# A change to a kernel

A Trainium2 kernel in raw Bass. Each change is traced through the code before it is run; then its result is given, and at the end why.

## The inputs

From the reference program:

~~~python
D_MODEL = 1024
BATCH = 1
SEQ = 256
DEPTH = 2
GRID_W = 64
CTX_LEN = 256
N_EVEN = (DEPTH + 1) // 2
N_ODD = DEPTH // 2
N_MOD = 6
A_HEAD_DIM = 64
A_WIDTH = D_MODEL // 2
A_HEADS = A_WIDTH // A_HEAD_DIM
DECAY_RANK = 64
ICLR_RANK = 64
GATE_RANK = 128
DECAY_SCALE = math.exp(-0.5)
GN_EPS = 64e-5
A_PROJ = 3 * A_WIDTH + 2 * DECAY_RANK + 2 * ICLR_RANK + GATE_RANK
A_SPLITS = (A_WIDTH, 2 * A_WIDTH, 3 * A_WIDTH,
            3 * A_WIDTH + DECAY_RANK, 3 * A_WIDTH + 2 * DECAY_RANK,
            3 * A_WIDTH + 2 * DECAY_RANK + ICLR_RANK, 3 * A_WIDTH + 2 * DECAY_RANK + 2 * ICLR_RANK)
B_WIDTH = D_MODEL // 2
B_BLOCK_DIM = 64
B_BLOCKS = B_WIDTH // B_BLOCK_DIM
CONV_W = 4
LRU_C = 8.0
EVEN_PROJ = A_PROJ + 2 * B_WIDTH
EVEN_MIX = A_WIDTH + B_WIDTH
C_QK_DIM = 64
C_V_DIM = 2 * C_QK_DIM
C_HEADS = D_MODEL // C_V_DIM
C_WIDTH = C_HEADS * C_V_DIM
Q_BLOCK = 128
ROPE_BASE = 10000.0
N_KEYS = 128
N_EXPERTS = N_KEYS * N_KEYS
PEER_HEADS = 8
PEER_QDIM = 256
~~~

The reference program's inputs, by name, type and shape:

~~~text
x: float32 [1, 256, 1024]
c: float32 [1, 1024]
ctx: float32 [1, 256, 1024]
c_ctx: float32 [1024]
w_mod: float32 [2, 1024, 6144]
b_mod: float32 [2, 6144]
even_w_in: float32 [1, 1024, 2944]
even_mu: float32 [1, 1920]
even_w_out: float32 [1, 1024, 1024]
rwkv_w0: float32 [1, 2, 512]
rwkv_w_up: float32 [1, 2, 64, 512]
rwkv_a0: float32 [1, 2, 512]
rwkv_a_up: float32 [1, 2, 64, 512]
rwkv_g_up: float32 [1, 128, 512]
rwkv_k_k: float32 [1, 512]
rwkv_k_a: float32 [1, 512]
rwkv_r_k: float32 [1, 8, 64]
rwkv_ln_w: float32 [1, 512]
rwkv_ln_b: float32 [1, 512]
lru_conv_w: float32 [1, 4, 512]
lru_conv_b: float32 [1, 512]
lru_wa: float32 [1, 2, 8, 64, 64]
lru_ba: float32 [1, 2, 512]
lru_wx: float32 [1, 2, 8, 64, 64]
lru_bx: float32 [1, 2, 512]
lru_lam: float32 [1, 2, 512]
attn_w_qkv: float32 [1, 1024, 3072]
attn_q_g: float32 [1, 64]
attn_k_g: float32 [1, 64]
attn_lam_q1: float32 [1, 64]
attn_lam_k1: float32 [1, 64]
attn_lam_q2: float32 [1, 64]
attn_lam_k2: float32 [1, 64]
attn_sub_g: float32 [1, 128]
attn_w_o: float32 [1, 1024, 1024]
peer_w_q: float32 [2, 1024, 2048]
peer_keys: float32 [2, 2, 128, 128]
peer_u: float32 [2, 16384, 1024]
peer_v: float32 [2, 16384, 1024]
~~~

## The kernel

This version passes the check below. Parts that the changes do not touch are left out, as marked.

~~~python
import math
from contextlib import ExitStack
import numpy as np
import concourse.bass as bass
from concourse import mybir
F32 = mybir.dt.float32
U32 = mybir.dt.uint32
ALU = mybir.AluOpType
ACT = mybir.ActivationFunctionType
AX = mybir.AxisListType.X
P = 128
D = 1024
KD = D // P
TILES = 4
TOK = TILES * P
SEG = TOK // 2
HEADS = 8
HD = 64
AW = HEADS * HD
PAIRS = AW // P
A_CHUNKS = 15
IN_CHUNKS = 23
MOD_CHUNKS = 6 * D // 512
FIRST_CHUNKS = 2 * D // 512
GROUPS = 4
MOD_RING, MOD_SLOTS = 4, 4
# ... lines 27 to 47 left out
class Phase:
    made = 0
    def __init__(self, nc, psum=True):
# ... lines 51 to 54 left out
    def sb(self, name, shape, dt=F32):
        return self.stack.enter_context(self.nc.sbuf_tensor(f"{name}_{Phase.made}", shape, dt))
# ... lines 57 to 62 left out
    def __exit__(self, *why):
        if why[0] is None and self.handles:
# ... lines 65 to 67 left out
def constants():
    i = np.arange(P)
    t, j = i[:, None], i[None, :]
    half = P // 2
    centre = [(t < half) * 1.0, (t >= half) * 1.0]
    tri = np.stack([(t <= j) * 1.0 - centre[0], (t >= j) * 1.0 - centre[1]], 1)
    ends = np.stack([np.stack([centre[0], centre[1]], 1)[:, :, 0], np.stack([centre[1], centre[0]], 1)[:, :, 0]], 1)
    seen = np.stack([np.concatenate([t < j, t <= j], 1), np.concatenate([t > j, t >= j], 1)], 1)
    lev = np.zeros((P, 2, LEVELS - 1, half), np.uint32)
    for n in range(LEVELS - 1):
        b = 1 << n
        low = ((t // (2 * b)) == (j // (2 * b))) & ((t // b) % 2 == 1) & ((j // b) % 2 == 0)
        for d, mask in enumerate((low, low.T)):
            lev[:half, d, n], lev[half:, d, n] = mask[:half, :half], mask[half:, half:]
    inv = ROPE_BASE ** (-np.arange(16) / 16.0)
    n = np.arange(SEG)
    tab = np.zeros((SEG, 2, 2, 2, 16), np.float32)
    for axis, pos in enumerate((n // 64, n % 64)):
        ang = (pos[:, None].astype(np.float32) * inv[None].astype(np.float32)).astype(np.float64)
        tab[:, 0, axis] = np.cos(ang)[:, None]
        tab[:, 1, axis, 0], tab[:, 1, axis, 1] = -np.sin(ang), np.sin(ang)
    f = np.float32
    return {
        "c_ident": np.eye(P, dtype=f),
# ... lines 92 to 98 stand in the diff
    }
def modulation(nc, a, ident, X, scol, sel, z, zT, wring, spare, modcol, load_next):
    HALVES, RING = 2 * FIRST_CHUNKS, MOD_RING
    TURN = 4
    with Phase(nc) as ph:
        cin = ph.sb("cin", [P, KD, 2])
# ... lines 105 to 107 left out
        acc = spare[:, 0:2]
        scolz = spare[:, 2, 0:32 * KD].rearrange("p (k c) -> p k c", k=KD)
        ss = ph.sb("ss", [P, TILES])
        ps = ph.ps
# ... lines 112 to 118 left out
        with nc.Block() as block:
            @block.sync
            def _(sp):
# ... lines 122 to 125 left out
                sp.dma_start(ident[:], a["c_ident"]).then_inc(ident_in, 16)
# ... lines 127 to 136 left out
            def _(act):
# ... lines 138 to 144 left out
                def turned(gs):
                    for g in gs:
                        act.wait_ge(tr_mm, g + 1)
                        t, half = g // 2, 4 * (g % 2)
                        nc.scalar.activation(zT[:, half:half + 4, t * P:(t + 1) * P],
# ... lines 150 to 192 left out
            def _(pe):
                def turn(gs):
                    for g in gs:
# ... lines 196 to 199 left out
                        for c in range(4):
                            k = 4 * (g % 2) + c
                            m = nc.tensor.transpose(ps[:, TURN + g % 4, c * P:(c + 1) * P], z[:, t, k * P:(k + 1) * P], ident[:])
# ... lines 203 to 229 left out
                columns_of(nc, pe, ps[:, TURN], row, ident, row_done).then_inc(col_mm, 1)
def columns_of(nc, pe, bank, row, ident, row_done):
    for n in range(FIRST_CHUNKS):
        if row_done is not None:
            pe.wait_ge(row_done, n + 1)
        for c in range(4 * n, 4 * n + 4):
            m = nc.tensor.transpose(bank[:, 2 * c:2 * c + 2], row[:, c * P:(c + 1) * P], ident[0:2, 0:2])
    return m
def shift_scale_act(nc, modcol, layer, zT, source, ks, segs, done=None):
# ... lines 239 to 247 left out
def groups(nc, bank, scol, weight, ks):
    for i, k in enumerate(ks):
        g = 32 * (k % GROUPS)
        m = nc.tensor.matmul(bank[g:g + 32], scol[:, k], weight[:, i], start=(k < GROUPS), stop=(k >= KD - GROUPS))
    return m
LRU_CHUNKS = [(0, c) for c in range(FIRST_CHUNKS, MOD_CHUNKS)]
LATE_CHUNKS = MOD_CHUNKS - FIRST_CHUNKS
def keep_busy(nc, bank, ident, rhs, count):
    for _ in range(count):
        nc.tensor.matmul(bank, ident, rhs, start=True, stop=True)
def half_chunk(a, i):
    layer, c = LRU_CHUNKS[i // 2]
# ... lines 260 to 262 left out
def row_of(mod, layer, seg, part):
    return mod[layer, seg, part * D:(part + 1) * D].partition_broadcast(P)
def normalise(nc, ident, X, mod, modcol, zT, z, load_next):
    BANK = lambda k, seg: 4 * seg + k // 2
    with Phase(nc) as ph:
        ss = ph.sb("ss", [P, TILES])
        row = ph.sb("row", [2, 2 * D])
        ps = ph.ps
# ... lines 271 to 273 left out
        with nc.Block() as block:
# ... lines 275 to 307 left out
            def _(pe):
                keep_busy(nc, ps[:, 0], ident[:], X[:, 0, 0:512], 4)
                pe.wait_ge(row_in, 16)
                columns_of(nc, pe, ps[:, 7], row, ident, None).then_inc(col_mm, 1)
# ... lines 312 to 320 left out
def project_even(nc, a, ident, zT, paR, rkv, kk, low, xb, gateF, wmod, wmod_in, wring, w_in, gw, gcol, gate_in):
    RING, PADS, BANKS, SEGW = IN_RING, 3, 4, SEG + 4
# ... lines 323 to 326 left out
    with Phase(nc) as ph:
# ... lines 328 to 334 left out
        ps = ph.ps
# ... lines 336 to 338 left out
        with nc.Block() as block:
            @block.sync
            def _(sp):
                sp.dma_start(mu[:, 0], a["mu"]).then_inc(c_in, 16)
                sp.dma_start(cw[:], a["conv"]).then_inc(c_in, 16)
                sp.dma_start(k_k[:], a["rows"][:, 0]).then_inc(c_in, 16)
# ... lines 345 to 371 left out
            def _(act):
                act.wait_ge(zero_done, 1)
                for c in range(IN_CHUNKS):
                    act.wait_ge(mm_done, c + 1)
                    if c < PADDED:
                        if c >= PADS:
                            act.wait_ge(pad_used, c - PADS + 1)
                        bank = ps[:, c % BANKS].rearrange("p (s t) -> p s t", s=2)
                        nc.scalar.activation(pads[:, c % PADS, :, 2:2 + SEG], bank, ACT.Copy).then_inc(evac_done, 1)
# ... lines 381 to 383 left out
                    for g in TURNED.get(c, ()):
                        act.wait_ge(turn_mm, g + 1)
                        nc.scalar.activation(rkv[:, g % 3, g // 3], ps[:, 6 + g % 2], ACT.Copy).then_inc(turned, 1)
# ... lines 387 to 390 left out
            def _(dve):
# ... lines 392 to 401 left out
                for c in range(IN_CHUNKS):
# ... lines 403 to 416 left out
                    if c < A_CHUNKS:
                        dst = (paR[:, c] if c < 12 else low[:, c - 12]).rearrange("p (s t) -> p s t", s=2)
# ... lines 419 to 423 left out
                    else:
                        q = c - A_CHUNKS
                        dst = xb[:, q].rearrange("p (s t) -> p s t", s=2)
                        step(nc.vector.tensor_scalar(dst, pad[:, :, 0:SEG], cw[:, q, 0:1], cw[:, q, TAPS:TAPS + 1],
                                                     ALU.mult, ALU.add))
                        for j in range(1, TAPS - 1):
                            step(nc.vector.scalar_tensor_tensor(dst, pad[:, :, j:j + SEG], cw[:, q, j:j + 1], dst,
                                                                ALU.mult, ALU.add))
                        nc.vector.scalar_tensor_tensor(dst, pad[:, :, TAPS - 1:TAPS - 1 + SEG], cw[:, q, TAPS - 1:TAPS],
                                                       dst, ALU.mult, ALU.add).then_inc(pad_used, 1)
def rglru(nc, a, xb, gateF, yT, mod, scol, sel, wmod, wmod_in, rows, row_out, gw, gcol, gate_in):
    with Phase(nc) as ph:
# ... lines 436 to 447 left out
        brow, row = rows[0:2], rows[32:34]
        ps = ph.ps
# ... lines 450 to 458 left out
        with nc.Block() as block:
            @block.sync
            def _(sp):
                for i in range(MOD_RING, 2 * len(LRU_CHUNKS)):
# ... lines 463 to 465 left out
            def _(pool):
                def bias(n):
                    layer, c = LRU_CHUNKS[n]
# ... lines 469 to 472 left out
                for n in range(len(LRU_CHUNKS)):
                    layer, c = LRU_CHUNKS[n]
                    pool.wait_ge(row_done, n + 1)
                    pool.dma_start(mod[layer, :, c * 512:(c + 1) * 512], row[:, n % SLOTS]).then_inc(row_out[n % SLOTS], 16)
                    if n + SLOTS < len(LRU_CHUNKS):
# ... lines 478 to 545 left out
            def _(dve):
# ... lines 547 to 565 left out
                def scan(u):
                    q = u % 4
                    y = yT[:, 4 + q]
# ... lines 569 to 581 left out
                def mod_row(n):
# ... lines 583 to 586 left out
                    nc.vector.scalar_tensor_tensor(row[:, n % SLOTS], ps[0:2, 6 + n % 2], plus_one(LRU_CHUNKS[n][1]), brow[:, n % SLOTS],
# ... lines 588 to 593 left out
                        mod_row(u - 3)
                    b = u % 2
                    dve.wait_ge(a_done, 3 * u + 3)
                    nc.vector.scalar_tensor_tensor(vv[:, u], tn[:, b, 1], 1.0, tn[:, b, 0], ALU.add, ALU.mult).then_inc(v_done, 1)
                    for q in SCAN_AT.get(u, ()):
                        scan(q)
# ... lines 600 to 606 stand in the diff
    for n, (_, t) in enumerate(UNITS):
        seen_tile.setdefault(t, n)
# ... lines 609 to 615 stand in the diff
        up = ph.sb("up", [P, 2, 2, AW])
        lr = ph.sb("lr", [P, 2, 2, TOK])
        lw = ph.sb("lw", [P, AW])
        na = ph.sb("na", [P, AW])
        t1 = ph.sb("t1", [P, AW])
# ... lines 621 to 623 left out
        qb = ph.sb("qb", [P, 2, HEADS, 2, HD])
        bn = ph.sb("bn", [P, 2, AW])
        kb = ph.sb("kb", [P, 2, AW])
        ends = ph.sb("ends", [P, 2, PAIRS, 2])
        qrF = ph.sb("qrF", [P, 2, PAIRS, 2, P])
# ... lines 629 to 638 stand in the diff
        RpF = X[:].rearrange("p (a b) t -> p a (b t)", b=2)
        GT = low[:, WD, 0:PAIRS * HD].rearrange("p (a v) -> p a v", a=PAIRS)
        H = low[:, AD, 0:PAIRS * HD].rearrange("p (a v) -> p a v", a=PAIRS)
        S = ph.sb("S", [P, 2, PAIRS, HD])
        S0 = ph.sb("S0", [P, PAIRS, HD])
        ps = ph.ps
        sub_done, eyes_done, full_zero, full_done = ph.sems("sub_done", "eyes_done", "full_zero", "full_done")
        (up_in, c_in, lr0_zero, lr1_zero, state_zero, pre_done, lora_mm, lora_th, lw_done, na_done, sums_mm, exp_done, ends_mm, ends_done, q_done, rb_done, bn_done, kb_done, qb_done,
         tr_mm, tr_done, pool_own, dve_own, ae_mm, bf_mm, seen_done, bv_mm, bv_done, init_done, x_mm, x_done, tt_done, tv_done, y_mm, y_done,
         wu_mm, wu_low, wu_high, r_mm, r_done, g_mm, g_done, s0_done, s_mm, s_done, o_mm, o_done) = ph.sems(
            "up_in", "c_in", "lr0_zero", "lr1_zero", "state_zero", "pre_done", "lora_mm", "lora_th", "lw_done", "na_done", "sums_mm", "exp_done", "ends_mm", "ends_done", "q_done", "rb_done",
            "bn_done", "kb_done", "qb_done", "tr_mm", "tr_done", "rwkv_pool", "rwkv_dve", "ae_mm", "bf_mm", "seen_done", "bv_mm", "bv_done",
            "init_done", "x_mm", "x_done", "tt_done", "tv_done", "y_mm", "y_done", "wu_mm", "wu_low", "wu_high", "r_mm", "r_done", "g_mm",
            "g_done", "s0_done", "s_mm", "s_done", "o_mm", "o_done")
        half = lambda h: slice(HD * (h % 2), HD * (h % 2) + HD)
# ... lines 654 to 657 left out
        blocks_of = (slice(0, HD), slice(HD, P))
        state_at = lambda h: slice(HD * (h // 2), HD * (h // 2) + HD)
        by_pair = lambda bank: ps[:, bank, 0:PAIRS * HD].rearrange("p (a v) -> p a v", a=PAIRS)
        in_bank = lambda h: slice(HD * (h % 4), HD * (h % 4) + HD)
        bank_heads = lambda bank: ps[:, bank, 0:4 * HD].rearrange("p (h t) -> p h t", h=4)
        place = lambda h: (h % 4) // 2 * 256
        AE_BANKS, BF_BANKS = (6, 7, 4, 5), (0, 1, 2, 3)
# ... lines 665 to 668 left out
        BV_AT, BV_COPY_AT, SUMS_AT, TURN_AT = 2, 3, 2, {4: (0, 1), 5: (2,), 6: (3,)}
        with nc.Block() as block:
            @block.sync
            def _(sp):
                sp.dma_start(up[:], a["up"]).then_inc(up_in, 16)
# ... lines 674 to 681 stand in the diff
                    d, t = UNITS[n]
                    if n >= 1:
                        pe.wait_ge(seen_done, 8 * n - 6)
                    for g in range(2):
                        nc.tensor.matmul(ps[:, 6 + g], lr[:, g, d, t * P:(t + 1) * P], up[:, g, d],
                                         start=True, stop=True).then_inc(lora_mm, 1)
                def sums(n):
                    d, t = UNITS[n]
# ... lines 690 to 692 left out
                def turn(n, part):
                    d, t = UNITS[n]
                    if 0 in part:
# ... lines 696 to 700 left out
                    for i in part:
                        src, ready = operands[i]
                        if i == 1:
                            pe.wait_ge(ends_done, n + 1)
                        if i >= 2:
                            pe.wait_ge(tr_done, 4 * n + i - 1)
                        pe.wait_ge(ready, n + 1)
                        for p in range(PAIRS):
# ... lines 709 to 720 stand in the diff
                    scores(n, bF, AE_BANKS, ae_mm, pair)
                keep_busy(nc, ps[:, 0], ident[:], kk[:, 0], 5)
                pe.wait_ge(up_in, 16)
                pe.wait_ge(pre_done, 4)
                lora(0)
                pe.wait_ge(c_in, 16 * 5)
                keep_busy(nc, ps[:, 0], ident[:], kk[:, 0], 1)
                sums(0)
# ... lines 729 to 735 stand in the diff
                    if n >= 1:
                        pe.wait_ge(g_done, 2 * n)
                    scores_ae(n, 2)
                    scores_ae(n, 3)
                    if n >= 1:
# ... lines 741 to 743 left out
                    for pair in BF_ORDER:
                        scores(n, kF, BF_BANKS, bf_mm, pair)
                    if n + 1 < NU:
                        lora(n + 1)
                    for lv in range(1, LEVELS - 1):
                        for g in range(2):
# ... lines 750 to 755 left out
                            if lv == 1:
                                pe.wait_ge(seen_done, 8 * n + 4)
                            if lv == 2:
                                pe.wait_ge(seen_done, 8 * n + 7 + g)
                            for h in range(4 * g, 4 * g + 4):
                                for rows in blocks_of:
                                    m = nc.tensor.matmul(ps[rows, x_bank(lv, g), in_bank(h)], NE[rows, h, 0, rows], T[rows, h], start=True, stop=True)
                            m.then_inc(x_mm, 1)
                        if lv == BV_AT:
                            for h in range(HEADS):
                                for rows in blocks_of:
                                    m = nc.tensor.matmul(ps[rows, 4, cols(h)], BF[:, h, 0, rows], rkv[:, 2, t, cols(h)], start=True, stop=True)
                            m.then_inc(bv_mm, 1)
                        for g in range(2):
                            if lv == 1:
                                pe.wait_ge(seen_done, 8 * n + 5 + g)
                            pe.wait_ge(x_done, 2 * ((LEVELS - 1) * n + lv - 1) + g + 1)
                            pe.wait_ge(tv_done, 2 * ((LEVELS - 2) * n + lv - 1) + g + 1)
                            for h in range(4 * g, 4 * g + 4):
                                for rows in blocks_of:
                                    m = nc.tensor.matmul(ps[rows, 2 + g, in_bank(h)], TT[rows, h], X[rows, h], start=True, stop=True)
                            m.then_inc(y_mm, 1)
                    def last_x(h):
                        return nc.tensor.matmul(ps[into[d], h // 4, in_bank(h)], NE[from_[d], h, 0, into[d]], T[from_[d], h], start=True, stop=True)
# ... lines 780 to 807 left out
                    for h in range(HEADS):
                        m = nc.tensor.matmul(ps[:, h // 4, (h % 4) * P:(h % 4) * P + P], TTf[:, d, h],
                                             qb[:, b, h].rearrange("p x d -> p (x d)"), start=True, stop=True)
                    m.then_inc(wu_mm, 1)
                    for h in range(HEADS):
                        nc.tensor.matmul(ps[half(h), 5, state_at(h)], kb[:, b, cols(h)], rkv[:, 2, t, cols(h)],
# ... lines 814 to 816 left out
                    for h in range(HEADS):
                        m = nc.tensor.matmul(ps[half(h), 2, pair_at(h)], W[:, cols(h)], NE[:, h, 1], start=True, stop=True)
                    m.then_inc(r_mm, 1)
                    for h in range(HEADS):
                        nc.tensor.matmul(ps[half(h), 4, state_at(h)], W[:, cols(h)], bn[:, b, cols(h)], start=True, stop=True)
                    for h in range(HEADS):
                        m = nc.tensor.matmul(ps[half(h), 5, state_at(h)], bn[:, b, cols(h)], U[:, cols(h)],
                                             start=False, stop=True, skip_group_check=True)
                    m.then_inc(g_mm, 1)
                    for h in range(HEADS):
                        nc.tensor.matmul(ps[half(h), 1, pair_at(h)], rkv[:, 2, t, cols(h)], BF[:, h, 1],
                                         start=(h < 2), stop=False, skip_group_check=True)
                    for h in range(HEADS):
                        nc.tensor.matmul(ps[half(h), 1, pair_at(h)], U[:, cols(h)], NE[:, h, 1],
# ... lines 831 to 833 left out
                    for h in range(HEADS):
                        m = nc.tensor.matmul(ps[half(h), 0, state_at(h)], GT[half(h), h // 2], S0[half(h), h // 2], start=True, stop=True)
                    m.then_inc(s_mm, 1)
                    pe.wait_ge(r_done, n + 1)
                    for h in range(HEADS):
                        m = nc.tensor.matmul(ps[half(h), 1, pair_at(h)], S0[half(h), h // 2], RpF[half(h), h // 2],
# ... lines 840 to 842 left out
            def _(act):
# ... lines 844 to 861 left out
                def turn(n, part):
                    b = n % 2
                    if 0 in part:
                        act.wait_ge(ends_mm, n + 1)
                        nc.scalar.activation(ends[:, b], ps[:, 7, 0:2 * PAIRS].rearrange("p (a b) -> p a b", b=2), ACT.Exp).then_inc(ends_done, 1)
                    for i in part:
                        act.wait_ge(tr_mm, 4 * n + i + 1)
                        if i < 2:
                            nc.scalar.activation(qrF[:, b, :, i], ps[:, 6 + i].rearrange("p (a t) -> p a t", a=PAIRS), ACT.Copy).then_inc(tr_done, 1)
# ... lines 871 to 875 left out
                for d in range(2):
                    rows = slice(HD * d, HD * d + HD)
                    nc.scalar.activation(lr[rows, 0, d], low[rows, WD], ACT.Tanh).then_inc(pre_done, 1)
                    nc.scalar.activation(lr[rows, 1, d], low[rows, AD], ACT.Copy).then_inc(pre_done, 1)
# ... lines 880 to 882 left out
                for n, (d, t) in enumerate(UNITS):
# ... lines 884 to 902 left out
            def _(pool):
# ... lines 904 to 906 left out
                def prepare(n):
                    d, t = UNITS[n]
                    b = n % 2
                    r, k = rkv[:, 0, t], rkv[:, 1, t]
# ... lines 911 to 914 left out
                    if n == 0:
                        step(tt(bn[:, b], na[:], kk[:, t], ALU.mult))
                        pool.wait_ge(exp_done, 3)
                        tt(bn[:, b], bn[:, b], ex[:, 1], ALU.mult).then_inc(bn_done, 1)
                        tt(qb[:, b, :, 0], split(kk[:, t]), split(ex[:, 2]), ALU.mult).then_inc(qb_done, 1)
# ... lines 920 to 925 left out
                    if seen_tile[t] == n:
                        step(nc.gpsimd.tensor_copy(KT[:, t], t1[:]))
                    else:
                        step(tt(KT[:, t], KT[:, t], t1[:], ALU.add))
                    step(tt(na[:], na[:], kk[:, t], ALU.mult))
# ... lines 931 to 935 left out
                    tt(qt[:], kk[:, t], ex[:, 2], ALU.mult).then_inc(q_done, 1)
# ... lines 937 to 939 left out
                    tt(qb[:, b, :, 0], split(kk[:, t]), split(ex[:, 2]), ALU.mult).then_inc(qb_done, 1)
                    pool.wait_ge(kb_done, n + 1)
                step(nc.gpsimd.memset(lr[:, :, 0], 0.0))
                nc.gpsimd.memset(lr[HD:HD + 1, :, 0], 1.0).then_inc(lr0_zero, 1)
                pool.wait_ge(lr0_zero, 1)
# ... lines 945 to 951 stand in the diff
                    if n >= 1:
                        pool.wait_ge(wu_mm, n)
                    nc.gpsimd.tensor_copy(TT[:], eyes[:].unsqueeze(1).broadcast_to([P, HEADS, HD])).then_inc(init_done, 1)
                    if n == 0:
                        prepare(0)
                    if n + 1 < NU:
                        prepare(n + 1)
            @block.vector
            def _(dve):
                step = Chain(dve, dve_own)
# ... lines 962 to 967 stand in the diff
                d, t = UNITS[0]
                dve.wait_ge(na_done, 1)
                step(nc.vector.tensor_scalar(t1[:], na[:], 1.0, None, ALU.add))
                step(tt(t1[:], t1[:], k_a[:], ALU.mult))
                step(tt(t1[:], t1[:], rkv[:, 1, t], ALU.mult))
                step(tt(t1[:], rkv[:, 1, t], t1[:], ALU.subtract))
# ... lines 974 to 978 left out
                exclusive(0)
                dve.wait_ge(exp_done, 3)
                tt(qt[:], kk[:, t], ex[:, 2], ALU.mult).then_inc(q_done, 1)
                tt(rb[:], rkv[:, 0, t], ex[:, 0], ALU.mult).then_inc(rb_done, 1)
                tt(kb[:, 0], t1[:], ex[:, 1], ALU.mult).then_inc(kb_done, 1)
# ... lines 984 to 998 stand in the diff
                    flat = lambda x, g: x[:, 4 * g:4 * g + 4].rearrange("p h t -> p (h t)")
                    def first_level(g):
                        dve.wait_ge(seen_done, 8 * n + 2 * g + 2)
                        for rows in blocks_of:
                            ins = nc.vector.copy_predicated(TT[rows, 4 * g:4 * g + 4], level[rows, 1 - d, 0].unsqueeze(1).broadcast_to([HD, 4, HD]),
                                                            NE[rows, 4 * g:4 * g + 4, 0, rows])
                            if rows is blocks_of[0]:
# ... lines 1006 to 1031 left out
                    for lv in range(1, LEVELS):
                        mask = level[:, d, min(lv, LEVELS - 2)].unsqueeze(1).broadcast_to([P, 4, HD])
                        if lv == SUMS_AT and n + 1 < NU:
                            exclusive(n + 1)
                        if lv == LEVELS - 1:
                            dve.wait_ge(full_zero, 1)
                            dve.wait_ge(tt_done, 2 * n + 2)
                            for rows in blocks_of:
                                nc.vector.tensor_copy(TTf[rows, d, :, rows], TT[rows]).then_inc(full_done, 1)
                        for g in range(2):
                            hs = slice(4 * g, 4 * g + 4)
                            dve.wait_ge(y_mm, 2 * ((LEVELS - 1) * n + lv - 1) + g + 1)
                            if lv < LEVELS - 1:
                                nc.vector.copy_predicated(T[:, hs], mask, bank_heads(2 + g)).then_inc(y_done, 1)
# ... lines 1046 to 1049 left out
                            else:
                                nc.vector.tensor_copy(TTf[from_[d], d, hs, into[d]], bank_heads(2 + g)[from_[d]]).then_inc(y_done, 1)
                    mid = ends[:, b, :, 0:1].broadcast_to([P, PAIRS, HD])
                    tail = ends[:, b, :, 1:2].broadcast_to([P, PAIRS, HD])
# ... lines 1054 to 1059 left out
                    nc.vector.tensor_tensor(RpF, ps[:, 2].rearrange("p (a t) -> p a t", a=PAIRS),
                                            qrF[:, b, :, 1], ALU.add).then_inc(r_done, 1)
                    dve.wait_ge(g_mm, n + 1)
                    nc.vector.tensor_tensor(GT, by_pair(4), eyes[:].unsqueeze(1).broadcast_to([P, PAIRS, HD]), ALU.add).then_inc(g_done, 1)
# ... lines 1064 to 1073 left out
                    if seen_tile[t] == n:
                        nc.vector.tensor_copy(O[:, t], ps[:, 1]).then_inc(o_done, 1)
                    else:
                        nc.vector.tensor_tensor(O[:, t], O[:, t], ps[:, 1], ALU.add).then_inc(o_done, 1)
def rwkv_finish(nc, a, ident, low, rkv, O, KT, yT, mod, scol, sel):
    with Phase(nc) as ph:
        rows = ph.sb("rows", [P, 2, AW])
# ... lines 1081 to 1094 left out
        scol_zero, scol_ready, o_read, part_mm, acc_done, rsum_mm, rsum_done, row_done, b_in, rows_out, row_own = ph.sems(
            "scol_zero", "scol_ready", "o_read", "part_mm", "acc_done", "rsum_mm", "rsum_done", "row_done", "b_in", "rows_out", "row_own")
        ps = ph.ps
# ... lines 1098 to 1103 left out
        wide = lambda x: stat(x).unsqueeze(2).broadcast_to([P, TILES * HEADS, HD])
        row = lambda i: rows[:, i].unsqueeze(1).broadcast_to([P, TILES, AW])
        with nc.Block() as block:
            @block.sync
            def _(sp):
                sp.dma_start(rows[:], a["rows"][:, 2:4]).then_inc(c_in, 16)
# ... lines 1110 to 1113 left out
                sp.dma_start(shift[:], a["rows"][0, 4].rearrange("(c p) -> p c", p=P), allow_slow_non_contiguous=True).then_inc(shift_in, 16)
# ... lines 1115 to 1117 left out
                sp.dma_start(mod[1, :, 0:2 * D], row_[:]).then_inc(rows_out, 16)
                sp.wait_ge(rows_out, 16)
            @block.scalar
            def _(act):
                nc.scalar.activation(sg[:], low[:, GD], ACT.Tanh, scale=0.5).then_inc(th_done, 1)
                act.wait_ge(o_read, 1)
                nc.scalar.activation(sq[:], O[:], ACT.Square).then_inc(sq_done, 1)
# ... lines 1125 to 1137 left out
            def _(pool):
                step = Chain(pool, pool_own)
                pool.wait_ge(c_in, 32)
                step(nc.gpsimd.tensor_tensor(KT[:], KT[:], rkv[:, 0], ALU.mult))
                nc.gpsimd.tensor_tensor(KT[:], KT[:], row(0), ALU.mult).then_inc(rk_done, 1)
# ... lines 1143 to 1151 left out
            def _(dve):
# ... lines 1153 to 1162 left out
                tt(heads(O[:]), heads(ps[:, 4:8]), wide(st), ALU.subtract).then_inc(o_read, 1)
# ... lines 1164 to 1168 left out
                step(tt(heads(O[:]), heads(O[:]), wide(st), ALU.mult))
# ... lines 1170 to 1175 left out
                for c in range(4):
                    cols = slice(c * P, (c + 1) * P)
                    tt(O[:, :, cols], O[:, :, cols], KT[:, :, cols], ALU.add).then_inc(sum_done, 1)
# ... lines 1179 to 1213 left out
def out_and_experts(nc, a, layer, ident, tiles, weight, yT, X, mod):
# ... lines 1215 to 1231 left out
    with Phase(nc) as ph:
# ... lines 1233 to 1271 left out
        ps = ph.ps
# ... lines 1273 to 1285 left out
        with nc.Block() as block:
            @block.sync
            def _(sp):
                for k in range(KD):
                    sp.dma_start(w_out[k], weight[:, k]).then_inc(w_in[k], 16)
                for i, seg in enumerate(SEGS):
                    sp.dma_start(gate[:, i], row_of(mod, layer, seg, GATE1)).then_inc(g1_in[i], 16)
                    for j, part in enumerate((SHIFT2, SCALE2)):
                        sp.dma_start(bc[:, j, i], row_of(mod, layer, seg, part)).then_inc(bc_in[i], 16)
# ... lines 1295 to 1321 left out
            def _(act):
# ... lines 1323 to 1345 left out
                def next_h(i):
                    nc.scalar.activation(hcur[:].unsqueeze(1), h[:, bass.ds(i, 1)], ACT.Copy).then_inc(h_ready, 1)
# ... lines 1348 to 1414 left out
            def _(pe):
# ... lines 1416 to 1470 left out
                nc.tensor.matmul(ps[:, 0, 0:P], ident[:], ident[:], start=True, stop=True).then_inc(mm_done, DIAGS)
# ... lines 1472 to 1519 left out
            def _(dve):
# ... lines 1521 to 1573 left out
                tt(eyes[:], ident[:, upper], ident[:, lower], ALU.add).then_inc(eyes_done, 1)
# ... lines 1575 to 1604 left out
                def unit(i, n, scored=None):
                    dve.sem_clear(route_own)
                    step = Chain(dve, route_own)
                    nc.vector.tensor_copy(wcur[:].unsqueeze(1), weights[:, bass.ds(n, 1)]).then_inc(unit_own, 1)
# ... lines 1609 to 1641 left out
def attention_qkv(nc, a, zT, qk, v, wring, w_in, scol, mod_acc):
# ... lines 1643 to 1647 left out
    with Phase(nc) as ph:
# ... lines 1649 to 1656 left out
        ps = ph.ps
        c_in, mm_done, ev_done, mean_done, std_done, own = ph.sems("c_in", "mm_done", "ev_done", "mean_done", "std_done", "qkv_dve")
        last_of = {c: max(i for i, p in enumerate(parts) if p[0] == c) for c in range(6)}
        with nc.Block() as block:
# ... lines 1661 to 1685 left out
            def _(act):
                for i, (c, t) in enumerate(parts):
                    half = slice(512 * (c % 2), 512 * (c % 2) + 512)
                    dst = v[:, t, half] if c >= 4 else qk[:, 2 + t, half] if c >= 2 else qk[:, t - 2, half]
                    act.wait_ge(mm_done, i + 1)
                    nc.scalar.activation(dst, ps[:, i % 8], ACT.Copy).then_inc(ev_done, 1)
# ... lines 1692 to 1741 left out
def attention(nc, a, ident, qk, v, oT, mod, mod_acc):
    NU = 2 * HEADS
    SCALE = HD ** -0.5
    DEEP, TURN, OUT = 3, 6, 7
    with Phase(nc) as ph:
# ... lines 1747 to 1767 left out
        ps = ph.ps
# ... lines 1769 to 1773 left out
        pair = lambda u: slice(2 * (u % DEEP), 2 * (u % DEEP) + 2)
        with nc.Block() as block:
# ... lines 1776 to 1786 left out
            def _(pe):
                def scores(u):
# ... lines 1789 to 1791 left out
                    for m in range(2):
                        rows = slice(HD * m, HD * m + HD)
# ... lines 1794 to 1809 left out
                for g in range(12):
# ... lines 1811 to 1814 left out
                    for c in range(4):
                        i, h = blocks[4 * g + c]
                        m = nc.tensor.transpose(ps[:, g % 6, c * P:(c + 1) * P], qk[:, i, h * P:(h + 1) * P], ident[:])
# ... lines 1818 to 1822 left out
                for u in range(NU):
# ... lines 1824 to 1830 left out
                    for k in range(TILES):
                        m = nc.tensor.transpose(ps[:, TURN, k * P:(k + 1) * P], A[:, u % 2, k * P:(k + 1) * P], ident[:])
                    m.then_inc(at_mm, 1)
                values(NU - 1)
                for g in range(4):
                    pe.wait_ge(on_done, g // 2 + 1)
                    for c in range(4):
                        m = nc.tensor.transpose(ps[:, g, c * P:(c + 1) * P], o[:, g // 2, 4 * (g % 2) + c], ident[:])
                    m.then_inc(ot_mm, 1)
            @block.scalar
            def _(act):
                act.wait_ge(ls_done, 1)
                nc.scalar.activation(ls[:], ls[:], ACT.Exp).then_inc(lam_exp, 1)
                for g in range(12):
                    act.wait_ge(tr_mm, g + 1)
                    dst = qT[:, 2 * g:2 * g + 2].rearrange("p h t -> p (h t)") if g < 4 else kT[:, g - 4]
                    nc.scalar.activation(dst, ps[:, g % 6], ACT.Copy).then_inc(tr_done, 1)
# ... lines 1848 to 1872 left out
                for g in range(4):
                    act.wait_ge(ot_mm, g + 1)
                    half = 4 * (g % 2)
                    nc.scalar.activation(oT[:, half:half + 4, (g // 2) * P:(g // 2 + 1) * P],
                                         ps[:, g].rearrange("p (c t) -> p c t", c=4), ACT.Copy).then_inc(ot_done, 1)
            @block.vector
            def _(dve):
# ... lines 1880 to 1888 left out
                def maxima(u):
                    nm = nmax[:, u % 2]
                    dve.wait_ge(s_mm, u + 1)
                    step(nc.vector.tensor_reduce(nm, ps[:, pair(u)], AX, ALU.max))
# ... lines 1893 to 1926 left out
                for t in range(2):
                    tt(o[:, t], o[:, t], ss[:, t].unsqueeze(2).broadcast_to([P, HEADS, P]), ALU.mult).then_inc(on_done, 1)
def build(nc, a, out):
    mod = nc.dram_tensor("modulation_rows", [2, 2, 6 * D], F32, kind="Internal").ap()
    with ExitStack() as ctx:
        def sb(stack, name, shape):
            return stack.enter_context(nc.sbuf_tensor(name, shape, F32))
        ident = sb(ctx, "ident", [P, P])
# ... lines 1935 to 1940 left out
        with ExitStack() as layer:
            yT = sb(layer, "yT", [P, KD, TOK])
            with ExitStack() as mixer:
                low = sb(mixer, "low", [P, 3, TOK])
                rkv = sb(mixer, "rkv", [P, 3, TILES, AW])
                kk = sb(mixer, "kk", [P, TILES, AW])
                mod_rows = yT[0:34, 0:MOD_SLOTS]
                rows_out = [nc.alloc_semaphore(f"mod_rows_out{i}") for i in range(MOD_SLOTS)]
                with ExitStack() as part:
                    xb = sb(part, "xb", [P, 4, TOK])
                    gateF = sb(part, "gateF", [P, 4, TOK])
                    wmod = sb(part, "wmod", [P, MOD_RING, GROUPS, 512])
                    gw = sb(part, "gw", [P, 16, P])
                    gcol = sb(part, "gcol", [P, 3, 8])
                    gate_in = [nc.alloc_semaphore("gate_c_in"), nc.alloc_semaphore("gate_w_in")]
                    with ExitStack() as inner:
# ... lines 1957 to 1961 left out
                        def load_first(sp):
                            for c in range(IN_RING):
                                sp.dma_start(wring[:, c], a["w_in"][c]).then_inc(w_in[c], 16)
                        modulation(nc, a, ident, X, scol, sel, z, zT, wmod, paR[:, 8:12], modcol, load_first)
                        project_even(nc, a, ident, zT, paR, rkv, kk, low, xb, gateF, wmod, wmod_in, wring, w_in, gw, gcol, gate_in)
# ... lines 1967 to 1973 stand in the diff
            oT = sb(layer, "oT", [P, KD, SEG])
            with ExitStack() as heads:
                mod_acc = sb(heads, "mod_acc", [P, LATE_CHUNKS, 512])
                qk = sb(heads, "qk", [P, 6, D])
                v = sb(heads, "v", [P, TILES, D])
                with ExitStack() as part:
                    zT = sb(part, "zT1", [P, KD, TOK])
                    wring = sb(part, "wqkv_ring", [P, QKV_RING, KD, 512])
# ... lines 1982 to 1985 left out
                    with ExitStack() as inner:
                        z = sb(inner, "z1", [P, TILES, D])
                        normalise(nc, ident, X, mod, modcol, zT, z, load_first)
                    attention_qkv(nc, a, zT, qk, v, wring, w_in, scol, mod_acc)
                attention(nc, a, ident, qk, v, oT, mod, mod_acc)
            out_and_experts(nc, a, 1, ident, latents, a["w_o"], oT, X, mod)
# ... lines 1992 to 2001 left out
def arrays(v):
    c = np.ascontiguousarray
    chunks = lambda w, n: c(w.reshape(KD, P, w.shape[-1] // n, n).transpose(2, 1, 0, 3))
    rows = lambda w: c(w.reshape(KD, P, D).transpose(1, 0, 2))
    col = lambda x: c(x.reshape(-1, P).T)
    rep = lambda x: c(np.broadcast_to(x, (P, *x.shape)))
    blocks = np.zeros((P, 2, 4, 2, P), np.float32)
# ... lines 2009 to 2012 left out
    up = np.zeros((P, 2, 2, AW), np.float32)
# ... lines 2014 to 2017 left out
    return {
        "x_tok": c(np.concatenate([v["ctx"][0], v["x"][0]], 0).reshape(TILES, P, D)),
        "cvec": c(np.stack([v["c_ctx"], v["c"][0]], -1).reshape(KD, P, 2).transpose(1, 0, 2)),
        "w_mod": np.stack([chunks(w, 512) for w in v["w_mod"]]),
# ... lines 2022 to 2024 left out
        "conv": c(np.concatenate([v["lru_conv_w"][0], v["lru_conv_b"]], 0).reshape(TAPS + 1, 4, P).transpose(2, 1, 0)),
        "gate_w": c(blocks.reshape(P, 16, P)),
        "gate_c": c(np.stack([col(v[n][0]) for n in ("lru_ba", "lru_bx", "lru_lam")], 1)),
        "up": up,
        "g_up": v["rwkv_g_up"][0],
        "rows": rep(np.stack([v["rwkv_k_k"][0], v["rwkv_k_a"][0], v["rwkv_r_k"][0].reshape(-1), v["rwkv_ln_w"][0],
                              v["rwkv_ln_b"][0]])),
        "w_out": rows(v["even_w_out"][0]),
        "w_q": np.stack([chunks(w, P) for w in v["peer_w_q"]]),
        "keys": c(v["peer_keys"].transpose(3, 0, 1, 2)),
        "uv0": np.concatenate([v["peer_u"][0], v["peer_v"][0]], -1),
        "uv1": np.concatenate([v["peer_u"][1], v["peer_v"][1]], -1),
        "w_qkv": chunks(v["attn_w_qkv"][0], 512),
        "qk_g": rep(np.concatenate([v["attn_q_g"], v["attn_k_g"]], 0)),
        "sub_g": rep(v["attn_sub_g"][0]),
        "lams": rep(np.stack([v[f"attn_lam_{n}"][0] for n in ("q1", "k1", "q2", "k2")])),
        "w_o": rows(v["attn_w_o"][0]),
        **constants(),
    }
def kernel(**inputs):
# ... lines 2045 to 2047 left out
    ins = arrays({k: np.asarray(x) for k, x in inputs.items()})
# ... lines 2049 to 2053 left out
~~~

## The check

Each version is built for the chip and then run in the instruction-level simulator with its race detector on. The run must end, and the outputs must be finite and agree with the reference within bounds. A version can fail by a data race, a semaphore race, a deadlock, NaN or inf, wrong values, a read of memory that it has not written, or a refusal by the build. The simulator fills memory that was never written with NaN and refuses most reads of bytes that still belong to an earlier tile.

## Change 1, to the kernel above

~~~diff
--- before.py
+++ after.py
@@ -92,7 +92,7 @@
         "c_sel": (t % 32 == np.arange(2)[None]).astype(f),
         "c_tri": tri.astype(f),
         "c_ends": np.ascontiguousarray(ends.astype(f)),
-        "c_seen": seen.astype(f),
+        "c_seen": seen.astype(np.uint32),
         "c_level": lev,
         "c_iota": np.tile(np.arange(TOPK, dtype=f), (P, 1)),
         "c_rope": np.ascontiguousarray(tab.reshape(2, P, 2, 64).transpose(1, 0, 2, 3)),
@@ -600,7 +600,7 @@
                 for u in range(5, 8):
                     mod_row(u)
                     scan(u)
-def rwkv_scan(nc, a, ident, low, rkv, kk, O, KT, rows_out):
+def rwkv_scan(nc, a, ident, low, rkv, kk, O, KT, spare, rows_out):
     UNITS = [(0, 0), (1, 1), (0, 1), (1, 0), (0, 2), (1, 3), (0, 3), (1, 2)]
     NU = len(UNITS)
     seen_tile = {}
@@ -609,7 +609,7 @@
     with Phase(nc) as ph:
         tri = ph.sb("tri", [P, 2, P])
         ends_w = ph.sb("ends_w", [P, 2, 2])
-        seen = ph.sb("seen", [P, 2, 2 * P])
+        seen = ph.sb("seen", [P, 2, 2 * P], U32)
         level = ph.sb("level", [P, 2, LEVELS - 1, HD], U32)
         eyes = ph.sb("eyes", [P, HD])
         k_a = ph.sb("k_a", [P, AW])
@@ -629,10 +629,10 @@
         bF = ph.sb("bF", [P, 2, PAIRS, P])
         kF = ph.sb("kF", [P, 2, PAIRS, P])
         NE2 = ph.sb("NE", [P, 2, HEADS, 2, P])
-        BF = ph.sb("BF", [P, HEADS, 2, P])
+        BF2 = ph.sb("BF", [P, 2, HEADS, 2, P])
         T = ph.sb("T", [P, HEADS, HD])
         TT = ph.sb("TT", [P, HEADS, HD])
-        TTf = ph.sb("TTf", [P, 2, HEADS, P])
+        TTf = spare.rearrange("p a t -> p (a t)").rearrange("p (d h t) -> p d h t", d=2, h=HEADS)
         X = ph.sb("X", [P, HEADS, HD])
         WU = ph.sb("WU", [P, 2, AW])
         W, U = WU[:, 0], WU[:, 1]
@@ -674,8 +674,6 @@
                 for dst, src in ((tri[:], a["c_tri"]), (k_a[:], a["rows"][:, 1]), (ends_w[:], a["c_ends"]), (seen[:], a["c_seen"]),
                                  (level[:], a["c_level"])):
                     sp.dma_start(dst, src).then_inc(c_in, 16)
-                for done in rows_out:
-                    sp.wait_ge(done, 16 * (len(LRU_CHUNKS) // len(rows_out)))
             @block.tensor
             def _(pe):
                 def lora(n):
@@ -709,12 +707,18 @@
                             m = nc.tensor.transpose(ps[:, 6 + i % 2, p * P:(p + 1) * P], src[:, p * P:(p + 1) * P], ident[:])
                         m.then_inc(tr_mm, 1)
                 def scores(n, side, banks, ready, pair):
-                    for h in (2 * pair, 2 * pair + 1):
-                        i = 2 * (h // 4) + h % 2
-                        m = nc.tensor.matmul(ps[:, banks[i], place(h):place(h) + 256], side[half(h), n % 2, pair], qrF[half(h), n % 2, pair],
-                                             start=True, stop=True)
-                        if pair % 2:
-                            m.then_inc(ready, 1)
+                    whole, part = blocks_of[::1 - 2 * UNITS[n][0]]
+                    for k in range(2):
+                        for h in (2 * pair, 2 * pair + 1):
+                            bank = ps[:, banks[2 * (h // 4) + h % 2], place(h):place(h) + 256]
+                            rows = (whole, part)[(h + k) % 2]
+                            if rows is whole or n == 0:
+                                m = nc.tensor.matmul(bank[rows], side[half(h), n % 2, pair, rows], qrF[half(h), n % 2, pair], start=True, stop=True)
+                            else:
+                                m = nc.tensor.matmul(bank[rows].rearrange("p (a t) -> p a t", a=2)[:, :, rows], side[half(h), n % 2, pair, rows],
+                                                     qrF[half(h), n % 2, pair, :, rows], start=True, stop=True)
+                            if k and pair % 2:
+                                m.then_inc(ready, 1)
                 def scores_ae(n, pair):
                     if pair < 2:
                         pe.wait_ge(tr_done, 4 * n + 4)
@@ -729,7 +733,7 @@
                 turn(0, range(4))
                 for n, (d, t) in enumerate(UNITS):
                     b = n % 2
-                    NE = NE2[:, b]
+                    NE, BF = NE2[:, b], BF2[:, b]
                     if n == 0:
                         scores_ae(n, 0)
                         scores_ae(n, 1)
@@ -945,7 +949,9 @@
                 nc.gpsimd.memset(S[:], 0.0).then_inc(state_zero, 1)
                 pool.wait_ge(state_zero, 1)
                 pool.wait_ge(c_in, 16 * 5)
-                nc.gpsimd.memset(TTf[:], 0.0).then_inc(full_zero, 1)
+                for done in rows_out:
+                    pool.wait_ge(done, 16 * (len(LRU_CHUNKS) // len(rows_out)))
+                nc.gpsimd.memset(TTf, 0.0).then_inc(full_zero, 1)
                 tt(eyes[:], ident[:, 0:HD], ident[:, HD:P], ALU.add).then_inc(eyes_done, 1)
                 pool.wait_ge(eyes_done, 1)
                 for n in range(NU):
@@ -962,6 +968,8 @@
                 tt = nc.vector.tensor_tensor
                 step(nc.vector.memset(lr[:, :, 1], 0.0))
                 nc.vector.memset(lr[0:1, :, 1], 1.0).then_inc(lr1_zero, 1)
+                step(nc.vector.memset(NE2[:], 0.0))
+                step(nc.vector.memset(BF2[:], 0.0))
                 dve.wait_ge(c_in, 16 * 5)
                 dve.wait_ge(state_zero, 1)
                 dve.wait_ge(eyes_done, 1)
@@ -984,15 +992,15 @@
                 step(nc.vector.tensor_copy(KT[:, t], t1[:]))
                 def masked(dst, bank, n, i):
                     h = heads_of(i)[0]
-                    nc.vector.tensor_tensor(dst[:, h:h + 3:2].rearrange("p h a t -> p h (a t)"),
-                                            ps[:, bank].rearrange("p (h t) -> p h t", h=2),
-                                            seen[:, UNITS[n][0]].unsqueeze(1).broadcast_to([P, 2, 2 * P]), ALU.mult).then_inc(seen_done, 1)
+                    nc.vector.copy_predicated(dst[:, h:h + 3:2].rearrange("p h a t -> p h (a t)"),
+                                              seen[:, UNITS[n][0]].unsqueeze(1).broadcast_to([P, 2, 2 * P]),
+                                              ps[:, bank].rearrange("p (h t) -> p h t", h=2)).then_inc(seen_done, 1)
                 def masked_ne(n, i):
                     dve.wait_ge(ae_mm, 4 * n + i + 1)
                     masked(NE2[:, n % 2], AE_BANKS[i], n, i)
                 def masked_bf(n, i):
                     dve.wait_ge(bf_mm, 4 * n + BF_ORDER.index(i) + 1)
-                    masked(BF, BF_BANKS[i], n, i)
+                    masked(BF2[:, n % 2], BF_BANKS[i], n, i)
                 for n, (d, t) in enumerate(UNITS):
                     b = n % 2
                     NE = NE2[:, b]
@@ -1967,7 +1975,7 @@
                     rglru(nc, a, xb, gateF, yT, mod, scol, sel, wmod, wmod_in, mod_rows, rows_out, gw, gcol, gate_in)
                 O = sb(mixer, "O", [P, TILES, AW])
                 KT = sb(mixer, "KT", [P, TILES, AW])
-                rwkv_scan(nc, a, ident, low, rkv, kk, O, KT, rows_out)
+                rwkv_scan(nc, a, ident, low, rkv, kk, O, KT, yT[:, 0:4], rows_out)
                 rwkv_finish(nc, a, ident, low, rkv, O, KT, yT, mod, scol, sel)
             out_and_experts(nc, a, 0, ident, every, a["w_out"], yT, X, mod)
         with ExitStack() as layer:
~~~

### Trace

1. The hunks, in order.
- `c_seen` becomes uint32.
- `rwkv_scan` gains `spare`.
- `seen` becomes U32, same shape.
- `BF` becomes `BF2` [P,2,8,2,128]; `TTf` becomes a view of `spare`.
- The `rows_out` waits leave the sync engine.
- `scores` issues 64-row matmuls, some with a narrowed strided output; it touches AE_BANKS, BF_BANKS, `ae_mm`, `bf_mm`.
- PE takes `BF = BF2[:, b]`.
- Pool waits on `rows_out`, then zeroes `TTf`.
- DVE zeroes `NE2` and `BF2`.
- `masked` becomes `copy_predicated`; `masked_bf` writes `BF2[:, n % 2]`.
- `build` passes `yT[:, 0:4]`.

2. Space. `BF` grows from 8·2·128·4 = 8192 to 16384 bytes per partition. `TTf` was 2·8·128·4 = 8192 bytes and is no longer allocated. The net change is 0.

3. The `TTf` view. `yT[:, 0:4]` is [128,4,512], 2048 contiguous floats, and 2·8·128 = 2048. Does it collide with other users of `yT`? `mod_rows = yT[0:34, 0:MOD_SLOTS]` covers the same chunks 0 to 3, and `rglru` sends `row[:, n % SLOTS]` out by DMA with `.then_inc(row_out[n % SLOTS], 16)`. MOD_CHUNKS = 12, FIRST_CHUNKS = 4, so 8 chunks over 4 semaphores give 32 each. The moved wait is `16 * (8 // 4)` = 32, placed directly before `memset(TTf, 0.0)` on Pool. All eight reads have completed by then. The `bias` loads into `brow` are left out; `mod_row` reads `brow` before its row goes out. `rglru`'s results go to `yT[:, 4 + q]`, outside the view. The writes of `rwkv_finish` to `yT` are left out and belong to a later phase. The memset is the first write of `TTf`, and DVE waits `full_zero` before filling it.

4. The removed sync waits. They held the phase open until the stores to `mod` landed. Pool now waits for the same values in the same phase, so that guarantee moves with them. The increments come from the previous phase and depend on nothing here, so Pool cannot stall in a cycle.

5. `whole` and `part`. For d=0 the slice step is 1: whole = 0:64, part = 64:128. For d=1 the step is −1: whole = 64:128, part = 0:64. With d=0, `seen` is `t < j` and `t <= j`, with t the partition. Rows 64:128 need j ≥ t ≥ 64, so only columns 64:128 of each half. With d=1, `t > j` and `t >= j`: rows 0:64 need only columns 0:64. The narrowed output `[:, :, rows]` covers exactly those columns. Shapes: `side[half(h), b, pair, rows]` is [64,64], the moving operand is [64,2,64], the output [64,2,64]. The whole case has moving [64,2,128] and output [64,256], the same pairing as before with M = 64. Output starts are partition 0 or 64, which the Trainium skill, "TensorE: Matmul & The Clock Gate", lists as legal tile positions.

6. Banks and row tiles. The bank index is 2·(h//4) + h%2. Pair 0: h=0 goes to banks[0], h=1 to banks[1], place 0. Pair 1: h=2 and h=3 go to banks[0] and banks[1], place 256. Pairs 2 and 3 repeat this on banks[2] and banks[3]. Even heads use `half(h)` = 0:64 and odd heads 64:128, so each bank only ever sees one row tile. For h=0, k=0 writes whole and k=1 writes part; for h=1 the order is reversed. Every matmul has `start=True, stop=True` and overwrites its own output, so cleared written-bits cost nothing.

7. Counts of `ready`. Increments fire for k=1 and odd pairs, once per head: pair 1 gives two (banks[0], banks[1]), pair 3 gives two. That is 4 per unit in the same bank order as before, matching `4 * n + i + 1`. Could an increment precede a write to its bank? For pair 1 the order is (k0,h2), (k0,h3), (k1,h2)+inc, (k1,h3)+inc. The first increment follows both h2 matmuls, and the page cited above states that matmuls complete in program order. The matmul still running then writes banks[1], not the bank DVE reads. Which pairs precede in `BF_ORDER` is unchanged, and its definition is left out.

8. The unwritten block. From n=1 on, the block of part rows × other columns is not rewritten, yet `copy_predicated` takes the whole bank as source. Is never-written PSUM read? At n=0 the condition `n == 0` makes both row halves write 256 columns for all four pairs of both sides, so banks 0 to 7 are fully written in this phase. At n=1 (d=1) the skipped block is rows 0:64 × columns 64:128, holding older data of the same `ps` tensor; `seen[:, 1]` is 0 there. At n=7 (d=1) it is the same, and at n=2 (d=0) it is rows 64:128 × columns 0:64, also mask 0. A predicated copy drops those elements, so stale values do not propagate. Earlier writers of these banks were ordered before the former full matmul by unchanged PE waits, hence before `ready`.

9. Masked-out elements of the destination. They must now stay zero. UNITS has d = 0,1,0,1,0,1,0,1, so d equals n % 2 on every trip. `NE2[:, 0]` and `BF2[:, 0]` always get mask 0, and slot 1 always gets mask 1. Positions outside the mask keep the memset's 0. A single `BF` would have mixed both masks; `BF2` prevents that. The memsets go through `step` of the DVE `Chain`, whose body is left out; many stepped instructions and the `ae_mm` wait lie between them and the first `masked`. No printed line writes `NE` or `BF` other than `masked`. PE reads only after `seen_done`, still 8 per unit.

10. The name `BF`. PE rebinds it per unit for `BF[:, h, 0, rows]` and `BF[:, h, 1]`. In the DVE function the only printed use was in `masked_bf`, now changed; the left-out DVE lines are not judged. Overwriting slot n % 2 conflicts with reads from unit n−2, older than the n−1 reads the former waits covered.

11. Operands of `copy_predicated`. The argument order is destination, mask, data, as in `copy_predicated(T[:, hs], mask, bank_heads(2 + g))`. The mask is a U32 SBUF broadcast [128,2,256], the data one fp32 PSUM input [128,2,256]; the Trainium skill, "PSUM — Partial Sum Buffer", allows VectorE one PSUM tensor input. All operands start at partition 0. The destination `(a t)` merges contiguous dims inside `BF2[:, b]`. The `seen` load is uint32 to U32 with no cast, on the sync queue, like `level`; the input declaration is left out. `c_in` still receives 5·16.

12. Weighing. No printed line yields a fault. The riskiest new access is the DVE read of the bank block that later units skip; `n == 0` closes the unwritten case and the zero mask closes the stale case. Next is the `TTf` memset over `mod_rows`, closed by the `rows_out` waits on Pool. The remaining risk is the builder's handling of the strided 64-row matmul output and left-out lines. The forecast is a pass.

Verdict before the run: it passes the check (chance of passing: 80 in 100).

### Result

The version passed the check. It also gave the right result on a Trainium2 chip.

## Why change 1 passed

A near version read memory that it had not written, or went out of bounds:

~~~text
RuntimeError: Attempt to read data for psum tensor psum_4 (id: 4) accessed memory that's potentially conflicting with
  - psum_3 (line 54, 
~~~

From that version to this one:

~~~diff
--- before.py
+++ after.py
@@ -713,5 +713,5 @@
                             bank = ps[:, banks[2 * (h // 4) + h % 2], place(h):place(h) + 256]
                             rows = (whole, part)[(h + k) % 2]
-                            if rows is whole:
+                            if rows is whole or n == 0:
                                 m = nc.tensor.matmul(bank[rows], side[half(h), n % 2, pair, rows], qrF[half(h), n % 2, pair], start=True, stop=True)
                             else:
~~~

The fragile access is in `masked`: `copy_predicated` takes the whole bank `ps[:, bank]` as its source, 128 partitions by 512 columns. The narrowed matmul in `scores` writes only `[:, :, rows]` for the `part` rows, skipping 64 rows by 64 columns in each of a head's two 128-column halves. The line `if rows is whole or n == 0` makes unit 0 write 256 columns on both row halves at `place` 0 and 256, so every score bank is filled once in this phase. Later units read older bytes of the same tensor there, and `seen` is 0 on them.

The near version lacks `or n == 0`. Its read of `psum_4` met bytes that still belonged to `psum_3`. The message names no instruction; the reader is likely `masked` at unit 0, on a bank that neither `lora(0)` (banks 6 and 7) nor `keep_busy` (bank 0) had filled.

The deciding rule follows from the message together with the one differing line, and the message does not state it: the whole source pattern counts as read, whatever the mask holds. The Trainium skill, "PSUM — Partial Sum Buffer", differs: unwritten bytes keep their old data and remain readable. The near version on a chip is not run. Before the change, one full 128-row matmul per head filled each bank.

The trace in hindsight. Step 8 decided it: it asked whether the skipped block is ever unwritten and closed that with `n == 0`, the very condition the near version lacks. Step 6 says "each bank only ever sees one row tile"; that holds inside `scores` alone, since `ps[rows, 2 + g, in_bank(h)]` takes two row tiles, `TT[rows, h]` for both `blocks_of`, each into its own partitions. Steps 3 (`bias`, `rwkv_finish`), 7 (`BF_ORDER`), 8 (earlier PE waits), 9 (`Chain`), 10 and 11 (input declaration) rested partly on left-out lines. The result settles step 12's doubts: the builder accepts the strided 64-row output, and the left-out lines raised no fault in the runs made.

To carry over. When a matmul is narrowed to skip part of a PSUM bank that a `copy_predicated` still names whole as its source, check that some instruction of the same phase writes the skipped block before the first read, and that the mask is 0 there on every later trip.
